# A change to a kernel

A Trainium2 kernel in Tile. Each change is traced through the code before it is run; then its result is given, and at the end why.

## The inputs

From the reference program:

~~~python
D_MODEL = 1024
BATCH = 1
SEQ = 256
DEPTH = 2
CHUNK = 128
N_SGU_GROUPS = 8
SGU_WIDTH = D_MODEL
SGU_GROUP = SGU_WIDTH // N_SGU_GROUPS
DIFF_HEAD_DIM = 64
N_DIFF_HEADS = D_MODEL // (2 * DIFF_HEAD_DIM)
DIFF_QK_WIDTH = N_DIFF_HEADS * 2 * DIFF_HEAD_DIM
DIFF_V_WIDTH = N_DIFF_HEADS * 2 * DIFF_HEAD_DIM
Q_BLOCK = 128
ROPE_THETA = 10000.0
N_BRANCH = 2
IN_WIDTH = 2 * SGU_WIDTH + 2 * DIFF_QK_WIDTH + DIFF_V_WIDTH + N_BRANCH * D_MODEL
SPLITS = [SGU_WIDTH, 2 * SGU_WIDTH, 2 * SGU_WIDTH + DIFF_QK_WIDTH,
          2 * SGU_WIDTH + 2 * DIFF_QK_WIDTH,
          2 * SGU_WIDTH + 2 * DIFF_QK_WIDTH + DIFF_V_WIDTH]
D_FF = 2816
ALPHA = (2.0 * DEPTH) ** 0.25
BETA = (8.0 * DEPTH) ** -0.25
LN_EPS = 1e-5
kernel_name = "hybrid_sgu_diffattn_macaron_deepnorm"
_drawn_inputs = setup_inputs
def setup_inputs(seed: int = 0) -> dict:
    key = jax.random.key(seed)
    ks = jax.random.split(key, 20)
    f32 = jnp.float32
    nrm = lambda k, shape, s: jax.random.normal(k, shape, f32) * s
    x = jax.random.normal(ks[0], (BATCH, SEQ, D_MODEL), f32)
    w_in = nrm(ks[1], (DEPTH, D_MODEL, IN_WIDTH), D_MODEL ** -0.5)
    gate_b = nrm(ks[2], (DEPTH, N_BRANCH, D_MODEL), 0.02)
    sgu_ln_g = 1.0 + nrm(ks[3], (DEPTH, SGU_WIDTH), 0.02)
    sgu_ln_b = nrm(ks[4], (DEPTH, SGU_WIDTH), 0.02)
    sgu_w = nrm(ks[5], (DEPTH, N_SGU_GROUPS, CHUNK, CHUNK), CHUNK ** -0.5)
    sgu_b = 1.0 + nrm(ks[6], (DEPTH, N_SGU_GROUPS, CHUNK), 0.02)
    lam = nrm(ks[7], (DEPTH, 4, DIFF_HEAD_DIM), 0.1)
    diff_ln_g = 1.0 + nrm(ks[8], (DEPTH, 2 * DIFF_HEAD_DIM), 0.02)
    w_branch = jnp.concatenate([
        nrm(ks[9], (DEPTH, 1, SGU_WIDTH, D_MODEL), BETA * SGU_WIDTH ** -0.5),
        nrm(ks[10], (DEPTH, 1, DIFF_V_WIDTH, D_MODEL), BETA * DIFF_V_WIDTH ** -0.5)], axis=1)
    w_out = nrm(ks[11], (DEPTH, D_MODEL, D_MODEL), BETA * D_MODEL ** -0.5)
    ffn_w1 = nrm(ks[12], (DEPTH, 2, D_MODEL, D_FF), D_MODEL ** -0.5)
    ffn_w3 = nrm(ks[13], (DEPTH, 2, D_MODEL, D_FF), D_MODEL ** -0.5)
    ffn_w2 = nrm(ks[14], (DEPTH, 2, D_FF, D_MODEL), BETA * D_FF ** -0.5)
    ln_g = 1.0 + nrm(ks[15], (DEPTH, 3, D_MODEL), 0.02)
    ln_b = nrm(ks[16], (DEPTH, 3, D_MODEL), 0.02)
    return {"x": x, "w_in": w_in, "gate_b": gate_b, "sgu_ln_g": sgu_ln_g,
            "sgu_ln_b": sgu_ln_b, "sgu_w": sgu_w, "sgu_b": sgu_b, "lam": lam,
            "diff_ln_g": diff_ln_g, "w_branch": w_branch, "w_out": w_out,
            "ffn_w1": ffn_w1, "ffn_w3": ffn_w3, "ffn_w2": ffn_w2,
            "ln_g": ln_g, "ln_b": ln_b}
def setup_inputs(seed=0):
    import zlib
    import numpy as np
    out = dict(_drawn_inputs(seed))
    spreads = {}
    factors = {'gate_b': 8.0,
     'sgu_ln_g': 161.768,
     'sgu_ln_b': 161.522,
     'sgu_b': 96.049,
     'lam': 3.78,
     'diff_ln_g': 33.259}
    for name, (base, spread) in spreads.items():
        noise = np.random.default_rng([zlib.crc32(name.encode()), seed]).standard_normal(out[name].shape)
        drawn = base * np.exp(spread * noise) if base else spread * noise
        out[name] = __import__('jax').numpy.asarray(drawn.astype(out[name].dtype))
    for name, factor in factors.items():
        out[name] = (out[name] * factor).astype(out[name].dtype)
    return out
~~~

## The kernel

This version passes the check below.

~~~python
import math
from contextlib import ExitStack, contextmanager, nullcontext
import numpy as np
import concourse.bass as bass
import concourse.tile as tile
from concourse import mybir
from concourse._compat import with_exitstack
from concourse.masks import make_causal_mask, make_identity
F32 = mybir.dt.float32
F32R = mybir.dt.float32r
BF16 = mybir.dt.bfloat16
I32 = mybir.dt.int32
U16 = mybir.dt.uint16
AF = mybir.ActivationFunctionType
ALU = mybir.AluOpType
AX = mybir.AxisListType
P = 128
D = 1024
T = 256
NT = T // P
KT = D // P
DEPTH = 2
DFF = 2816
FT = DFF // P
NB = 5
FB = 4 * NB
FA = FB - 4
HEADS = 8
HD = 64
GROUPS = 8
ALPHA = (2.0 * DEPTH) ** 0.25
EPS = 1e-5
CH = 2048
HC = CH // 2
NEG = -1e30
TAIL = 8
ROPE_THETA = 10000.0
STEP = 1000
WARM = 37
BIG = 3e38
RAW, HL = 4, 8
RSQRT_START = -554050368.0
def lambda_init(layer):
    return 0.8 - 0.6 * math.exp(-0.3 * layer)
@with_exitstack
def trunk(ctx, tc, x, xT, w13a, w13b, w2, wb, wqk, wu, wg, wgr, wbr, wbrr, wo, gateb, gatebr, sgug, sgub, sguwT, sgubias, lam, diffg,
          lng, lnb, lngT, lnbT, cosT, sinT, out):
    nc = tc.nc
    V, A, G, PE = nc.vector, nc.scalar, nc.gpsimd, nc.tensor
    ctx.enter_context(tc.manual_schedule(engines={mybir.EngineType.PE}))
    const = ctx.enter_context(tc.tile_pool(name="const", bufs=1))
    raw_pool = ctx.enter_context(tc.tile_pool(name="raw", bufs=RAW))
    hi_pool = ctx.enter_context(tc.tile_pool(name="hi", bufs=HL))
    lo_pool = ctx.enter_context(tc.tile_pool(name="lo", bufs=HL))
    xs = ctx.enter_context(tc.tile_pool(name="xs", bufs=2))
    act = ctx.enter_context(tc.tile_pool(name="act", bufs=26))
    res = ctx.enter_context(tc.tile_pool(name="res", bufs=2))
    tmp = ctx.enter_context(tc.tile_pool(name="tmp", bufs=2))
    small = ctx.enter_context(tc.tile_pool(name="small", bufs=3))
    psum = ctx.enter_context(tc.tile_pool(name="psum", bufs=4, space=bass.MemoryType.PSUM))
    serial = [0]
    def name(s):
        serial[0] += 1
        return f"{s}_{serial[0]}"
    def bank():
        return psum.tile([P, 512], F32, tag="main", name=name("bank"))
    def side_bank():
        return psum.tile([P, 512], F32, tag="side", name=name("sbank"))
    def slots(s, n, dtype=F32):
        return [act.tile([P, 512], dtype, tag="slot", name=name(s)) for _ in range((n + 1) // 2)]
    def view(tiles, per=2):
        return lambda k: tiles[k // per][:, (k % per) * T : (k % per + 1) * T]
    def both(k):
        return x_cat[k // 4][:, k % 4]
    def parts(f):
        return (lambda k: f(k)[:, :T]), (lambda k: f(k)[:, T:])
    def t512(s, n=3):
        return tmp.tile([P, 512], F32, tag="main", name=name(s), bufs=n)
    def s512(s, n=4):
        return tmp.tile([P, 512], F32, tag="side", name=name(s), bufs=n)
    def sm(s, n, dtype=F32, bufs=2):
        return small.tile([P, n], dtype, tag=f"{s}{n}", name=name(s), bufs=bufs)
    chunk = [0]
    def step():
        chunk[0] += 1
        tc.cur_priority = chunk[0] * STEP
    tc.cur_priority = 0
    @contextmanager
    def soon():
        was = tc.cur_priority
        tc.cur_priority = max(0, was - 2 * STEP)
        yield
        tc.cur_priority = was
    clock = [0.0]
    tasks = []
    def beat(w):
        clock[0] += w
        for task in list(tasks):
            if task[0] <= clock[0]:
                turn(task)
    def turn(task):
        try:
            task[0] = clock[0] + next(task[1])
        except StopIteration:
            tasks.remove(task)
    def beside(task, delay):
        tasks.append([clock[0] + delay, task])
    def finish_tasks():
        while tasks:
            for task in list(tasks):
                turn(task)
    gate, behind_norm, sooner = [], [None], []
    latest, added, emptied, silu, turned_by, loaded, spread = [None, None], [None], [None], [None], [None], [None], [None]
    def behind(ins):
        return tc.issue_after(ins) if ins is not None else nullcontext()
    def stream(src, width=CH, sub=HC, lent=(), after=(None, None), pool=()):
        step()
        raw = raw_pool.tile([P, CH], F32, tag="raw", name=name("raw"))
        for g in gate:
            g[0] -= 1
        while len(gate) > 1 and gate[1][0] < 0:
            gate.pop(0)
        with behind(gate[0][1] if gate and gate[0][0] < 0 else None):
            loaded[0] = nc.sync.dma_start(raw[:, :width], src).ins
        out = []
        first = sooner.pop() if sooner else latest
        for o in range(0, width, HC):
            eng = G if o // HC in pool else V
            if o // HC in lent:
                hi, lo = ([act.tile([P, 512], F32R, tag="slot", name=name(n)) for _ in range(2)] for n in ("lhi", "llo"))
                at = [(hi[j], lo[j]) for j in range(2)]
            else:
                hi = hi_pool.tile([P, HC], F32R, tag="hi", name=name("whi"))
                lo = lo_pool.tile([P, HC], F32R, tag="lo", name=name("wlo"))
                at = [(hi[:, p : p + sub], lo[:, p : p + sub]) for p in range(0, HC, sub)]
            for p, (h, w) in zip(range(0, HC, sub), at):
                r = raw[:, o + p : o + p + sub]
                with behind(first[0]):
                    A.activation(h, r, AF.Copy)
                with behind(after[o // HC] or (first[1] if eng is V else None)):
                    eng.tensor_tensor(out=w, in0=r, in1=h.bitcast(F32), op=ALU.subtract)
            out.append((hi, lo))
        return out
    def planes(v):
        return v.bitcast(U16).rearrange("p (w c) -> p w c", w=2)
    def numbers(v):
        return v.bitcast(U16).rearrange("p (c w) -> p w c", w=2)
    def parted(src, out):
        for w in range(2):
            G.tensor_copy(out=planes(out)[:, w], in_=numbers(src)[:, w])
    def moved(src, out):
        return nc.sync.dma_start(out.bitcast(U16).rearrange("p (k t) -> p k t", t=P), src.bitcast(U16),
                                 transpose=True).ins
    def joined(src, out, eng):
        for w in range(2):
            eng.tensor_copy(out=numbers(out)[:, w], in_=planes(src)[:, w])
    def transposed(src, out, via, lead, first, second, eng):
        if lead:
            yield lead
        with behind(behind_norm[0] if lead else None):
            parted(src, out)
        yield first
        with behind(loaded[0]):
            moved(out, via)
        yield second
        joined(via, out, eng)
    def split(hi, lo, src, eng=V, after=(None, None)):
        with behind(after[0]):
            a = A.activation(hi, src, AF.Copy).ins
        with behind(after[1]):
            return a, eng.tensor_tensor(out=lo, in0=src, in1=hi.bitcast(F32), op=ALU.subtract).ins
    def rsqrt(v, eps):
        ve, y = sm("ve", 1), sm("yi", 1, I32)
        V.tensor_scalar(out=ve, in0=v, scalar1=eps, scalar2=None, op0=ALU.add)
        V.tensor_scalar(out=y, in0=ve.bitcast(I32), scalar1=-0.5, scalar2=RSQRT_START, op0=ALU.mult, op1=ALU.add)
        y = y.bitcast(F32)
        for e in (-26 / 27, -8 / 9, -2 / 3):
            a, z = sm("nwa", 1), sm("nwy", 1)
            V.tensor_scalar(out=a, in0=y, scalar1=y, scalar2=ve, op0=ALU.mult, op1=ALU.mult)
            V.tensor_scalar(out=z, in0=a, scalar1=3.0 * 2.0 ** e, scalar2=y, op0=ALU.subtract, op1=ALU.mult)
            y = z
        return y
    def rsqrt4(v, scale):
        ve, y = sm("ve", 4), sm("yi", 4, I32)
        G.tensor_scalar(out=ve, in0=v, scalar1=scale, scalar2=None, op0=ALU.mult)
        G.tensor_scalar(out=y, in0=ve.bitcast(I32), scalar1=-0.5, scalar2=RSQRT_START, op0=ALU.mult, op1=ALU.add)
        y = y.bitcast(F32)
        for e in (-26 / 27, -8 / 9, -2 / 3):
            a, z = sm("nwa", 4), sm("nwy", 4)
            G.tensor_tensor(out=a, in0=y, in1=y, op=ALU.mult)
            G.tensor_tensor(out=a, in0=a, in1=ve, op=ALU.mult)
            G.tensor_scalar(out=a, in0=a, scalar1=3.0 * 2.0 ** e, scalar2=None, op0=ALU.subtract)
            G.tensor_tensor(out=z, in0=a, in1=y, op=ALU.mult)
            y = z
        return y
    def three(ps, xh, xl, w_hi, w_lo, start, stop):
        for n, (w, xx) in enumerate([(w_hi, xh), (w_lo, xh), (w_hi, xl)]):
            PE.matmul(ps, xx, w, start=start and n == 0, stop=stop and n == 2)
    def gemm_a2(srcs, xc, zs, rs=lambda: s512("r"), scale=1.0):
        b, got = [], []
        for src in srcs:
            got += stream(src)
            for hi, _ in got[-2:]:
                b.append(bank())
                for k in range(KT):
                    PE.matmul(b[-1], hi[:, k * P : (k + 1) * P], xc(k), start=k == 0, stop=False)
                beat(0.65)
        for n, (_, lo) in enumerate(got):
            s = slice(n % 2 * T, (n % 2 + 1) * T)
            if n % 2 == 0:
                r, z = rs(), zs(n // 2)
            for k in range(KT):
                PE.matmul(b[n][:, :T], lo[:, k * P : (k + 1) * P], xc(k)[:, :T], start=False, stop=k == KT - 1)
            emptied[0] = A.activation(r[:, s], b[n][:, T:], AF.Copy, scale=scale).ins
            if scale == 1.0:
                a = V.tensor_tensor(out=z[:, s], in0=b[n][:, :T], in1=r[:, s], op=ALU.add)
            else:
                a = V.scalar_tensor_tensor(out=z[:, s], in0=b[n][:, :T], scalar=scale, in1=r[:, s], op0=ALU.mult,
                                           op1=ALU.add)
            added[0] = a.ins
            beat(0.35)
            if n % 2:
                yield n // 2, z
    def rows_b(ps, t, k0, piece, xh, xl, kts, c0=0, n=512, first=0):
        hi, lo = piece
        for j in range(2):
            k, o = k0 + j, j * 512 + c0
            wh, wl = (w[j][:, c0 : c0 + n] if isinstance(w, list) else w[:, o : o + n] for w in (hi, lo))
            three(ps[:, :n], xh(k)[:, t * P : (t + 1) * P], xl(k)[:, t * P : (t + 1) * P], wh, wl,
                  k == first, k == (first - 1) % kts)
        beat(n / 1024)
    def gemm_b(src, kts, xh, xl, done, tail=4, last=()):
        blocks = [[(bank(), c, n) for c, n in (last if t else ()) or ((0, 512),)] for t in range(NT)]
        held = []
        for c in range(0, kts, 4):
            nk = min(4, kts - c)
            for i, piece in enumerate(stream(src[:, c * 512 : (c + nk) * 512], nk * 512)):
                k = c + 2 * i
                if k >= kts - tail:
                    held.append((k, piece))
                    continue
                for t in range(NT):
                    for ps, o, n in blocks[t]:
                        rows_b(ps, t, k, piece, xh, xl, kts, o, n)
        for t in range(NT):
            for ps, o, n in blocks[t]:
                for k, piece in held:
                    rows_b(ps, t, k, piece, xh, xl, kts, o, n)
                done(t, ps[:, :n], o, n)
    def gemm_b2(srcs, xh, xl, done, norm=None, second=(0, 1), each=None):
        lent, after = [()] * 4, [(None, None)] * 4
        if norm:
            lent = [(0, 1), (0,), (), ()]
            after[1:3] = (None, None if norm.front == 1 else norm.ends[0]), [norm.ends[0]] * 2
        ps = [[bank() for _ in range(2)] for _ in range(NT)]
        got = [[None] * 4 for _ in range(2)]
        for t in range(NT):
            order = second if t else (0, 1)
            for c in order:
                if norm:
                    norm.ready(t, c)
                    after[3] = [norm.ends[1]] * 2
                for m in range(2):
                    n = 2 * c + m
                    if t == 0:
                        got[m][2 * c : 2 * c + 2] = stream(srcs[m][:, c * CH : (c + 1) * CH], sub=512, lent=lent[n],
                                                           after=after[n], pool=(1,) if norm and norm.front == 1 and n == 1 else ())
                    for i in range(2 * c, 2 * c + 2):
                        rows_b(ps[t][m], t, 2 * i, got[m][i], xh, xl, KT, first=order[0] * KT // 2)
                    if each and c == order[1]:
                        each(t, m, ps[t][m])
            with behind(latest[0] if t == 0 else None):
                done(t, ps[t])
    def gemm_first(srcs, done):
        step()
        ps = [[bank() for _ in range(2)] for _ in range(NT)]
        raw = [[raw_pool.tile([P, CH], F32, tag="raw", name=name("raw")) for _ in range(2)] for _ in range(2)]
        for k0, nk in ((0, 1), (1, 1), (2, 1), (3, 1), (4, 2), (6, 2)):
            xr = slots("xraw", 2)[0][:, : nk * T]
            nc.sync.dma_start(xr, xT[:, k0 * T : (k0 + nk) * T])
            c, k = k0 // 4, k0 % 4
            if nk == 2 or k % 2 == 0:
                w = [[p.tile([P, HC], F32R, tag=n, name=name("w" + n)) for p, n in ((hi_pool, "hi"), (lo_pool, "lo"))]
                     for _ in range(2)]
            for m in range(2):
                (A if k0 + m == 0 else nc.sync).dma_start(raw[c][m][:, k * 512 : (k + nk) * 512],
                                                          srcs[m][:, k0 * 512 : (k0 + nk) * 512])
            x = x_cat[c][:, k : k + nk]
            split(x[:, :, :T], x[:, :, T:], xr.rearrange("p (k t) -> p k t", k=nk))
            ws = [[[v[:, (k + j) % 2 * 512 : (k + j) % 2 * 512 + 512] for v in w[m]] for m in range(2)]
                  for j in range(nk)]
            for j in range(nk):
                for m in range(2):
                    split(*ws[j][m], raw[c][m][:, (k + j) * 512 : (k + j + 1) * 512])
            end = k0 + nk == KT
            for ts in ((0,), (1,)) if end else ((0, 1),):
                for j in range(nk):
                    for m in range(2):
                        hi, lo = ws[j][m]
                        for y, o in ((hi, 0), (hi, T), (lo, 0)):
                            for t in ts:
                                PE.matmul(ps[t][m], x[:, j, o + t * P : o + (t + 1) * P], y,
                                          start=k0 + j == 0 and o == 0 and y is hi,
                                          stop=k0 + j == KT - 1 and y is lo)
                        beat(0.25 * len(ts))
                if end:
                    done(ts[0], ps[ts[0]])
    warm = const.tile([P, P], BF16, name="warm")
    V.memset(warm, 0.0)
    A.activation(sm("first", 1), warm[:, :1], AF.Silu)
    b = side_bank()
    for _ in range(WARM):
        PE.matmul(b[:, :P], warm, warm, start=True, stop=True)
    x_cat = [xs.tile([P, 4, 512], F32R, tag="x", name=name("x")) for _ in range(2)]
    ident = const.tile([P, P], F32, name="ident")
    make_identity(nc, ident)
    mask = const.tile([P, T], F32, name="mask")
    cos_t = const.tile([P, T], F32, name="cos_t")
    sin_t = const.tile([P, T], F32, name="sin_t")
    dgs = const.tile([P, DEPTH], F32, name="dgs")
    gbh = const.tile([P, DEPTH, 2, KT], F32, name="gbh")
    ln_g, ln_b = (const.tile([P, DEPTH, 3, KT], F32, name=n) for n in ("ln_g", "ln_b"))
    neg_lam = []
    x_tok = [res.tile([P, D], F32, tag="y", name=name("xtok")) for _ in range(NT)]
    def setup(after):
        G.memset(mask[:, :P], 0.0)
        make_causal_mask(nc, mask[:, P:], NEG)
        lam_t = s512("lam").rearrange("p (l f d) -> p l f d", l=DEPTH, f=4)
        for dst, src in ((x_tok[0], x[:P, :]), (x_tok[1], x[P:, :]), (cos_t, cosT), (sin_t, sinT), (dgs, diffg),
                         (gbh, gateb), (ln_g, lngT), (ln_b, lnbT), (lam_t, lam.partition_broadcast(P))):
            first = dst
            while len(first.shape) > 2:
                first = first[:, 0]
            V.tensor_copy(first[:, :1], after)
            G.dma_start(dst, src)
        yield 12
        with behind(added[0]):
            V.tensor_scalar(out=gbh, in0=gbh, scalar1=0.5, scalar2=None, op0=ALU.mult)
        pr = s512("lampr").rearrange("p (l f d) -> p l f d", l=DEPTH, f=4)[:, :, :2]
        for j in range(2):
            with behind(added[0]):
                V.tensor_tensor(out=pr[:, :, j], in0=lam_t[:, :, 2 * j], in1=lam_t[:, :, 2 * j + 1], op=ALU.mult)
        ls = const.tile([P, DEPTH, 2], F32, name="ls")
        V.tensor_reduce(out=ls, in_=pr, op=ALU.add, axis=AX.X)
        A.activation(ls, ls, AF.Exp)
        for l in range(DEPTH):
            nl = const.tile([P, 1], F32, name=f"neg_lam{l}")
            V.tensor_scalar(out=nl, in0=ls[:, l, 1:2], scalar1=ls[:, l, 0:1], scalar2=-lambda_init(l),
                            op0=ALU.subtract, op1=ALU.add)
            neg_lam.append(nl)
            with behind(added[0]):
                V.tensor_scalar(out=dgs[:, l : l + 1], in0=dgs[:, l : l + 1], scalar1=1.0 - lambda_init(l),
                                scalar2=None, op0=ALU.mult)
    def bc_load(src, after):
        t = res.tile([P, D], F32, tag="bc", name=name("bc"), bufs=2)
        V.tensor_copy(t[:, :1], after)
        spread[0] = G.dma_start(t, src.partition_broadcast(P)).ins
        return t
    class Norm:
        def __init__(self, l, i, scale, eps, after, last=False):
            self.scale, self.eps, self.last, self.done, self.front = scale, eps, last, set(), i
            self.ends, self.xhi, self.xlo = [None] * NT, {}, {}
            self.gT, self.bT = (v[:, l, i] for v in (ln_g, ln_b))
            self.y = x_tok
            self.group = 256 if last else 512
            self.st = [sm("st", D // self.group * 6, bufs=2) for _ in range(NT)]
            self.g, self.b = bc_load(lng[l, i], after), bc_load(lnb[l, i], after)
            if last:
                A.activation(self.g, self.g, AF.Copy, scale=-0.5)
                self.minus = s512("minus")
                A.activation(self.minus[:, :P], ident, AF.Copy, scale=-1.0)
                self.eps_t = self.minus[:, 2 * P : 2 * P + 1]
                V.memset(self.eps_t, eps)
                with behind(silu[0]):
                    A.activation(sm("first", 1), mask[:, :1], AF.Sqrt)
            else:
                self.via = []
                self.x = [xs.tile([P, 4, 512], F32R, tag="x", name=name("x")) for _ in range(2)]
        def part(self, t, c, ps):
            s = slice(c, c + ps.shape[1])
            with behind(self.xlo.get((0, 0)) if c else None):
                V.scalar_tensor_tensor(out=self.y[t][:, s], in0=self.y[t][:, s], scalar=self.scale, in1=ps,
                                       op0=ALU.mult, op1=ALU.add)
            for o in range(s.start, s.stop, self.group):
                g = o // self.group * 6
                V.bn_stats(out=self.st[t][:, g : g + 6], in_=self.y[t][:, o : o + self.group])
            if self.last and t == NT - 1 and s.stop < D:
                V.tensor_tensor(out=self.y[t][:, s], in0=self.y[t][:, s], in1=self.g[:, s], op=ALU.mult)
        def finish(self, t, waits):
            y = self.y[t]
            mv = sm("mv", 2)
            V.bn_aggr(out=mv, in_=self.st[t])
            if not self.last:
                r = rsqrt(mv[:, 1:2], self.eps)
                halves = slice(0, 512), slice(512, D)
                if t:
                    self.via += [t512("nvia") for _ in halves]
                for h in (0, 1) if t else (1, 0):
                    s = halves[h]
                    with behind(self.ends[t]):
                        self.ends[t] = V.tensor_scalar(out=y[:, s], in0=y[:, s], scalar1=mv[:, 0:1], scalar2=r,
                                                       op0=ALU.subtract, op1=ALU.mult).ins
                    if t:
                        self.ends[t] = self.plane(V, t, h, 1)
                if t == 0:
                    self.via.append(s512("nvia"))
                    for w in range(2):
                        self.ends[t] = self.plane(V, 0, 1, w)
                    beside(self.turned(waits), 0)
                else:
                    beside(self.sent(), 1.2)
                    beside(self.tokens(1), 10.8)
                return
            cuts = [slice(*c) for c in ((768, D), (512, 768), (0, 512))]
            ve, sd, r, a = (sm(n, 1) for n in ("ve", "nwy", "nwa", "nwy"))
            G.tensor_scalar(out=ve, in0=mv[:, 1:2], scalar1=self.eps, scalar2=None, op0=ALU.add)
            A.activation(sd, mv[:, 1:2], AF.Sqrt, bias=self.eps_t)
            rows = [y[:, s] for s in cuts]
            if t == NT - 1:
                rows[1:] = [side_bank()[:, : s.stop - s.start] for s in cuts[1:]]
                for b, s in zip(rows[1:], cuts[1:]):
                    PE.matmul(b, ident, y[:, s], start=True, stop=False)
                diag = self.minus[:, P : 2 * P]
                A.activation(diag, self.minus[:, :P], AF.Copy, scale=mv[:, 0:1])
                for b, s in zip(rows[1:], cuts[1:]):
                    PE.matmul(b, diag, self.g[:, s], start=False, stop=True)
            for s in cuts[: 1 if t == NT - 1 else 3]:
                V.scalar_tensor_tensor(out=y[:, s], in0=y[:, s], scalar=mv[:, 0:1], in1=self.g[:, s],
                                       op0=ALU.subtract, op1=ALU.mult)
            V.reciprocal(out=r, in_=sd)
            V.tensor_scalar(out=a, in0=r, scalar1=r, scalar2=ve, op0=ALU.mult, op1=ALU.mult)
            V.tensor_scalar(out=r, in0=a, scalar1=3.0, scalar2=r, op0=ALU.subtract, op1=ALU.mult)
            for n, (s, v) in enumerate(zip(cuts, rows)):
                V.scalar_tensor_tensor(out=y[:, s], in0=v, scalar=r, in1=self.b[:, s], op0=ALU.mult, op1=ALU.add)
                (nc.sync, A)[n % 2].dma_start(out[t * P : (t + 1) * P, s], y[:, s])
        def plane(self, eng, t, h, w):
            p, y = planes(self.via[2 * t + h - 1])[:, w], numbers(self.y[t][:, h * 512 : (h + 1) * 512])[:, w]
            return (A.activation(p, y, AF.Copy) if eng is A else eng.tensor_copy(out=p, in_=y)).ins
        def turned(self, wait):
            yield wait
            b = side_bank()
            for k in range(4):
                PE.transpose(b[:, k * P : (k + 1) * P], self.y[0][:, k * P : (k + 1) * P], ident)
            self.affine(0, 0, b, s512("xf"), (4,))
            yield 9
            yield from self.tokens(0)
        def tokens(self, t):
            with behind(added[0] if self.front else self.xlo[1, 1]):
                for v, op in ((self.g, ALU.mult), (self.b, ALU.add)):
                    V.tensor_tensor(out=self.y[t], in0=self.y[t], in1=v, op=op)
            yield 0
        def sent(self):
            two = [s512("ntwo")]
            with behind(loaded[0]):
                gate.append([3, moved(self.via[0], two[0])])
            yield 0.2
            self.affine(0, 1, self.via[0], self.via[0], (2, 2), two[0])
            with soon():
                for h in range(2):
                    self.plane(A, 1, h, 0)
            yield 0.4
            two += [s512("ntwo") for _ in range(2)]
            for h in range(2):
                last = moved(self.via[1 + h], two[1 + h])
            gate.append([2, last])
            yield 0.7
            self.affine(1, 0, self.via[1], self.via[1], (1, 1, 2), two[1])
            yield 1.7
            self.affine(1, 1, self.via[2], self.via[2], (2, 2), two[2])
        def affine(self, t, h, src, xf, pieces, two=None):
            self.done.add((t, h))
            k = 0
            with soon():
                for n in pieces:
                    if two is not None and k % 2 == 0:
                        for w in range(2):
                            i, o = planes(two)[:, w, k * P : (k + 2) * P], numbers(src)[:, w, k * P : (k + 2) * P]
                            if (t, h) == (1, 0):
                                V.tensor_copy(out=o, in_=i)
                            elif w:
                                behind_norm[0] = G.tensor_copy(out=o, in_=i).ins
                            else:
                                A.activation(o, i, AF.Copy)
                    for j in range(k, k + n):
                        s, f = slice(j * P, (j + 1) * P), slice(h * 4 + j, h * 4 + j + 1)
                        A.activation(xf[:, s], src[:, s], AF.Identity, scale=self.gT[:, f], bias=self.bT[:, f])
                    hi, lo = (self.x[h][:, k : k + n, o + t * P : o + (t + 1) * P] for o in (0, T))
                    last = split(hi, lo, xf[:, k * P : (k + n) * P].rearrange("p (k t) -> p k t", k=n),
                                 G if (t, h) == (0, 1) else V)
                    k += n
            self.xhi[t, h], self.xlo[t, h] = last
            if (t, h) == (1, 1):
                latest[:] = last
                sooner.append((self.xhi[0, 1], self.xlo[1, 0]))
        def ready(self, t, h):
            assert (t, h) in self.done, (t, h)
        def close(self):
            nonlocal x_cat
            if not self.last:
                x_cat = self.x
            return self
    def ffn(l, f, i, norm, last=False):
        xh, xl = parts(both)
        h_hi = [act.tile([P, 512], F32R, tag="slot", name=name("hhi")) for _ in range(FT // 2)]
        h_lo = [act.tile([P, 512], F32R, tag="slot", name=name("hlo")) for _ in range(FT // 2)]
        hh, hl = view(h_hi), view(h_lo)
        def front(n, wait):
            def done(t, ps):
                pool, tag = ((act, "val"), (res, "bc"))[n % 2]
                p = pool.tile([P, D], F32, tag=tag, name=name("planes"), bufs=2).rearrange("p (w c) -> p w c", w=2)
                s = p[:, 1]
                with behind(norm.xhi[1, 0] if norm and (n, t) == (0, 0) else None):
                    silu[0] = A.activation(s, ps[0], AF.Silu).ins
                added[0] = V.tensor_tensor(out=s, in0=s, in1=ps[1], op=ALU.mult).ins
                beside(turned(n, t, s, p, wait[t]), 0)
                if norm is None and (n, t) == (1, 0):
                    beside(setup(s[:, :1]), 0)
            return done
        def turned(n, t, s, p, wait):
            lead = 3.5 if n == 0 and norm else 0
            yield from transposed(s, p[:, 0], p[:, 1], lead, wait - lead, 0.6, G)
            x = p[:, 0].rearrange("p (k t) -> p k t", k=4)
            yield 0.6
            for j in range(2):
                k = (n * 4 if n < NB - 1 else FT - 4) // 2 + j
                hi, lo = (v[k].rearrange("p (k t) -> p k t", k=2)[:, :, t * P : (t + 1) * P] for v in (h_hi, h_lo))
                f = x[:, 2 * j : 2 * j + 2]
                with behind(silu[0]):
                    A.activation(hi, f, AF.Copy)
                with behind(added[0]):
                    V.tensor_tensor(out=lo, in0=f, in1=hi.bitcast(F32), op=ALU.subtract)
        for n in range(NB):
            srcs = [w13b[l, f, m * NB + n] for m in range(2)]
            if n == 0 and norm is None:
                gemm_first(srcs, front(n, (10.3, 10.3)))
            else:
                gemm_b2(srcs, xh, xl, front(n, (13.3, 10.3)), norm=norm if n == 0 else None)
        for j in range(FA, FT - 4, 2):
            for m, z in gemm_a2([w13a[l, f, j - FA + m] for m in range(2)], both, lambda m: t512("silu")):
                s = z[:, :T]
                silu[0] = A.activation(s, s, AF.Silu).ins
                V.tensor_tensor(out=s, in0=s, in1=z[:, T:], op=ALU.mult)
                split(hh(j + m), hl(j + m), s)
        ln = Norm(l, i, 2.0 * ALPHA, 4.0 * EPS, s[:, :1], last)
        gemm_b(w2[l, f, 0], FT, hh, hl, lambda t, p, c, n: ln.part(t, 0, p))
        def done(t, p, c, n):
            ln.part(t, 512 + c, p)
            if c + n == 512:
                ln.finish(t, 1.9)
        gemm_b(w2[l, f, 1], FT, hh, hl, done, tail=14, last=((0, 256), (256, 256)) if last else ())
        return ln.close()
    def mixer(l, i, norm):
        xh, xl = parts(both)
        V_, VAL_ = 0, 1
        val = [act.tile([P, 2, 512], F32, tag="val", name=name("val"), bufs=2) for _ in range(NT)]
        def got_val(t, ps):
            for h in range(2):
                with behind(norm.xhi[1, 0]):
                    A.activation(val[t][:, h], ps[h], AF.Copy)
        gemm_b2([wb[l, VAL_, 0], wb[l, VAL_, 1]], xh, xl, got_val, norm=norm)
        hb = slots("hb", 2 * KT, F32R)
        def rope(src, scale):
            (_, z), = gemm_a2([src], both, lambda m: slots("z", 2)[0], lambda: t512("r"), scale)
            sw, r = t512("swap"), slots("qk", 2)[0]
            for h in range(2):
                nc.sync.dma_start(sw[h::2, :], z[1 - h :: 2, :])
            r3, z3, s3 = (v.rearrange("p (j t) -> p j t", j=2) for v in (r, z, sw))
            c, s = (v.unsqueeze(1).to_broadcast([P, 2, T]) for v in (cos_t, sin_t))
            V.tensor_tensor(out=r3, in0=z3, in1=c, op=ALU.mult)
            turned_by[0] = G.tensor_tensor(out=s3, in0=s3, in1=s, op=ALU.mult).ins
            def rest():
                with behind(added[0]):
                    V.tensor_tensor(out=r, in0=r, in1=sw, op=ALU.add)
                yield 0
            beside(rest(), 1.55)
            return r
        def attend(hp, qT, kT):
            mx, sums = sm("mx", 8), sm("sums", 8)
            c4 = sm("c", 4)
            rc = sm("rc", 4)
            def rows(z, m, j, o, n):
                return z[m * HD : (m + 1) * HD, j * T + o : j * T + o + n]
            def scores(t):
                nk = (t + 1) * P
                banks = [side_bank() for _ in range(2)]
                for j in range(2):
                    for m in range(2):
                        PE.matmul(banks[m][:, j * nk : (j + 1) * nk], rows(qT, m, j, t * P, P), rows(kT, m, j, 0, nk),
                                  start=True, stop=True)
                return banks
            def exps(t, banks):
                nk = (t + 1) * P
                pp = []
                for m in range(2):
                    o = m * 4 + t * 2
                    p = s512("pp", 4)[:, : 2 * nk]
                    for j in range(2):
                        s, a = slice(j * nk, (j + 1) * nk), slice(o + j, o + j + 1)
                        V.tensor_tensor_reduce(out=p[:, s], in0=banks[m][:, s], in1=mask[:, T - nk :], scale=-1.0,
                                               scalar=BIG, op0=ALU.add, op1=ALU.min, accum_out=mx[:, a])
                        A.activation(p[:, s], p[:, s], AF.Exp, bias=mx[:, a], scale=-1.0, accum_out=sums[:, a])
                    pp.append(p)
                return pp
            def less(t, pp, out):
                nk = (t + 1) * P
                for j in range(2):
                    s = slice(j * nk, (j + 1) * nk)
                    V.scalar_tensor_tensor(out=out[:, s], in0=pp[1][:, s], scalar=c4[:, t * 2 + j : t * 2 + j + 1],
                                            in1=pp[0][:, s], op0=ALU.mult, op1=ALU.add)
                return out
            banks = [scores(t) for t in (1, 0)]
            second, first = exps(1, banks[0]), exps(0, banks[1])
            yield 1.2
            with behind(added[0]):
                V.reciprocal(out=rc, in_=sums[:, 4:])
            V.scalar_tensor_tensor(out=c4, in0=rc, scalar=neg_lam[l], in1=sums[:, :4], op0=ALU.mult, op1=ALU.mult)
            d1, d0, aT1 = (slots(n, 2)[0] for n in ("d", "d", "aT"))
            d0, aT0 = d0[:, :T], d0[:, T:]
            less(1, second, d1)
            less(0, first, d0)
            yield 1.7
            with behind(turned_by[0]):
                for d, a in ((d1, aT1), (d0, aT0)):
                    parted(d, a)
            yield 2
            for d, a in ((d1, aT1), (d0, aT0)):
                moved(a, d)
            yield 3.6
            with behind(emptied[0]):
                for d, a in ((d1, aT1), (d0, aT0)):
                    for w in range(2):
                        A.activation(numbers(a)[:, w], planes(d)[:, w], AF.Copy)
            yield 2 if hp else 1.5
            b = side_bank()
            for j in range(2):
                h = hp * 2 + j
                v = [val[c][:, h // 4, (h % 4) * P : (h % 4 + 1) * P] for c in range(2)]
                PE.matmul(b[:, j * P : (j + 1) * P], aT0[:, j * P : (j + 1) * P], v[0], start=True, stop=True)
                for c in range(2):
                    PE.matmul(b[:, T + j * P : T + (j + 1) * P], aT1[:, (j * 2 + c) * P : (j * 2 + c + 1) * P],
                               v[c], start=c == 0, stop=c == 1)
            on = slots("on", 2)[0]
            A.activation(on, b, AF.Copy)
            ss, s2 = sm("ss", 4), sm("s2", 4)
            A.activation(s2, sums[:, :4], AF.Square, scale=(2 * HD * EPS) ** 0.5)
            for q in range(4):
                s = slice(q * P, (q + 1) * P)
                A.activation(d1[:, s], on[:, s], AF.Square, accum_out=ss[:, q : q + 1])
            yield 0.8
            with behind(turned_by[0]):
                G.tensor_tensor(out=ss, in0=s2, in1=ss, op=ALU.add)
            r = rsqrt4(ss, 1.0 / (2 * HD))
            yield 3.6 if hp < 3 else 2.6
            for q in range(4):
                s = slice(q * P, (q + 1) * P)
                with behind(emptied[0]):
                    A.activation(on[:, s], on[:, s], AF.Copy, scale=r[:, q : q + 1])
            yield 0.4
            onT = slots("onT", 2)[0]
            parted(on, onT)
            yield 3.4 if hp < 2 else 1.4
            moved(onT, on)
            yield 1.8
            with behind(added[0]):
                joined(on, onT, V)
            yield 0.3
            dl = dgs[:, l : l + 1]
            for j in range(2):
                hi, lo = (hb[hp * 2 + j][:, o : o + T].rearrange("p (t c) -> p t c", t=NT) for o in (0, T))
                f = onT.rearrange("p (t j c) -> p j t c", t=NT, j=2)[:, j]
                with behind(emptied[0]):
                    A.activation(hi, f, AF.Copy, scale=dl)
                with behind(added[0]):
                    V.scalar_tensor_tensor(out=lo, in0=f, scalar=dl, in1=hi.bitcast(F32), op0=ALU.mult,
                                            op1=ALU.subtract)
        for hp in range(HEADS // 2):
            qT = rope(wqk[l, hp, 0], HD ** -0.5)
            kT = rope(wqk[l, hp, 1], 1.0)
            beside(attend(hp, qT, kT), 4.5 + 2.1 * hp)
            if hp == 1:
                gbias = bc_load(gatebr[l], qT[:, :1])
        gates, grow = [], []
        def gate_rows(br):
            gr = [slots("gr", 2)[0] for _ in range(NT)]
            grow.append(gr)
            def done(t, ps, c, n):
                added[0] = V.tensor_tensor(out=gr[t], in0=ps, in1=gbias[:, br * 512 : (br + 1) * 512], op=ALU.add).ins
                emptied[0] = A.activation(gr[t], gr[t], AF.Tanh, scale=0.5).ins
            gemm_b(wgr[l, br, 0], KT, xh, xl, done, tail=TAIL)
        def gate_columns(br):
            gt = slots("gate", KT // 2)
            gates.append(gt)
            for c in range(KT // 4):
                (_, b), = gemm_a2([wg[l, br, c]], both, lambda m: t512("gz"), lambda: t512("r"))
                for n in range(2):
                    s, k = slice(n * T, (n + 1) * T), KT // 2 + c * 2 + n
                    A.activation(gt[c][:, s], b[:, s], AF.Tanh, scale=0.5, bias=gbh[:, l, br, k : k + 1])
        for br in range(2):
            gate_rows(br)
            gate_columns(br)
        g_bc, b_bc = (bc_load(v[l], gates[0][0][:, :1]) for v in (sgug, sgub))
        us = []
        def u_part(gps):
            for gp in gps:
                uu = slots("u", 2)[0]
                us.append(uu)
                (_, uu), = gemm_a2([wu[l, gp]], both, lambda m: uu)
                A.activation(uu, uu, AF.Gelu)
        u_part((0, 1))
        vg = [act.tile([P, 2, 512], F32, tag="val", name=name("vg"), bufs=2) for _ in range(NT)]
        vst = [sm("vst", 12, bufs=2) for _ in range(NT)]
        for h in range(2):
            def got_v(t, ps, c, n):
                A.activation(vg[t][:, h], ps, AF.Gelu)
                V.bn_stats(out=vst[t][:, h * 6 : h * 6 + 6], in_=vg[t][:, h])
            gemm_b(wb[l, V_, h], KT, xh, xl, got_v)
        def settle():
            for t in range(NT):
                mv = sm("mv", 2)
                V.bn_aggr(out=mv, in_=vst[t])
                r = rsqrt(mv[:, 1:2], EPS)
                for h in range(2):
                    s = slice(h * 512, h * 512 + 512)
                    V.scalar_tensor_tensor(out=vg[t][:, h], in0=vg[t][:, h], scalar=mv[:, 0:1], in1=g_bc[:, s],
                                            op0=ALU.subtract, op1=ALU.mult)
                    V.scalar_tensor_tensor(out=vg[t][:, h], in0=vg[t][:, h], scalar=r, in1=b_bc[:, s],
                                            op0=ALU.mult, op1=ALU.add)
                    yield 1
        wsT, bsb = slots("wsT", 4), slots("bsb", 4)
        for h in range(2):
            s = slice(h * 512, h * 512 + 512)
            with behind(spread[0]):
                G.dma_start(wsT[h], sguwT[l][:, s])
            G.affine_select(out=wsT[h], in_=wsT[h], compare_op=ALU.is_ge, fill=0.0, base=0,
                            pattern=[[0, GROUPS // 2], [1, P]], channel_multiplier=-1)
            G.dma_start(bsb[h], sgubias[l][s].partition_broadcast(P))
        ha = slots("ha", 2 * KT, F32R)
        def spatial(gp):
            b = side_bank()
            for j in range(2):
                g = gp * 2 + j
                s = slice((g % 4) * P, (g % 4 + 1) * P)
                for t in range(NT):
                    PE.matmul(b[:, j * T + t * P : j * T + (t + 1) * P], vg[t][:, g // 4, s], wsT[g // 4][:, s],
                               start=True, stop=True)
            s1 = s512("sgu", 4)
            bias = bsb[gp // 2][:, (gp % 2) * T : (gp % 2 + 1) * T].rearrange("p (j t) -> p j t", j=2)
            for t in range(NT):
                V.tensor_tensor(out=s1.rearrange("p (j n t) -> p j n t", j=2, n=2)[:, :, t],
                                 in0=b.rearrange("p (j n t) -> p j n t", j=2, n=2)[:, :, t], in1=bias, op=ALU.add)
            V.tensor_tensor(out=s1, in0=s1, in1=us[gp], op=ALU.mult)
            for j in range(2):
                h = ha[gp * 2 + j]
                split(h[:, :T], h[:, T:], s1[:, j * T : (j + 1) * T])
            yield 0
        beside(settle(), 2.6)
        for gp in range(GROUPS // 2):
            beside(spatial(gp), 7.4 + 1.1 * gp)
        u_part((2, 3))
        m_hi, m_lo, turned_rows = [], [], [None, None]
        def branch_rows(br, h):
            def done(t, ps, c, n):
                g = grow[br][t]
                a = V.scalar_tensor_tensor(out=g, in0=g, scalar=1.0, in1=ps, op0=ALU.add, op1=ALU.mult)
                if br == 0:
                    a = V.tensor_tensor(out=g, in0=g, in1=grow[1][t], op=ALU.add)
                    beside(turned(t, g, grow[1][t]), 0)
                added[0] = a.ins
            gemm_b(wbrr[l, br, 0], KT, lambda k: h[k][:, :T], lambda k: h[k][:, T:], done, tail=8)
        def turned(t, g, p):
            if t == 0:
                parted(g, p)
            else:
                A.activation(planes(p)[:, 0], numbers(g)[:, 0], AF.Copy)
                G.tensor_copy(out=planes(p)[:, 1], in_=numbers(g)[:, 1])
            yield (3, 4.6)[t]
            with behind(loaded[0]):
                moved(p, g)
            joined(g, p, G)
            if t:
                yield 0.9
            for j in range(2):
                hi, lo = (v[j].rearrange("p (k t) -> p k t", k=2)[:, :, t * P : (t + 1) * P] for v in (m_hi, m_lo))
                f = p.rearrange("p (k t) -> p k t", k=4)[:, 2 * j : 2 * j + 2]
                with behind((settled[0] if t else emptied[0])):
                    a = A.activation(hi, f, AF.Copy)
                with behind((settled[1] if t else added[0])):
                    v = V.tensor_tensor(out=lo, in0=f, in1=hi.bitcast(F32), op=ALU.subtract)
            turned_rows[:] = a.ins, v.ins
        def branch_columns(br, h, groups):
            for cs in groups:
                for n, b in gemm_a2([wbr[l, br, c] for c in cs], lambda k: h[k], lambda m: t512("bz")):
                    g = gates[br][cs[n]]
                    V.scalar_tensor_tensor(out=g, in0=g, scalar=1.0, in1=b, op0=ALU.add, op1=ALU.mult)
                    yield cs[n], g
        branch_rows(1, hb)
        for _ in branch_columns(1, hb, ((0, 1),)):
            pass
        m_hi += slots("mhi", KT, F32R)
        m_lo += slots("mlo", KT, F32R)
        branch_rows(0, ha)
        for c, m in branch_columns(0, ha, ((0,), (1,))):
            V.tensor_tensor(out=m, in0=m, in1=gates[1][c], op=ALU.add)
            settled = split(m_hi[KT // 4 + c], m_lo[KT // 4 + c], m, after=turned_rows)
        ln = Norm(l, i, 2.0 * ALPHA, 4.0 * EPS, m[:, :1])
        gemm_b2([wo[l, 0], wo[l, 1]], view(m_hi), view(m_lo), lambda t, ps: ln.finish(t, 1.9), second=(1, 0),
                each=lambda t, h, ps: ln.part(t, h * 512, ps))
        return ln.close()
    norm = None
    for l in range(DEPTH):
        norm = ffn(l, 0, 0, norm)
        norm = mixer(l, 1, norm)
        norm = ffn(l, 1, 2, norm, last=l == DEPTH - 1)
_INS = ["x", "xT", "w13a", "w13b", "w2", "wb", "wqk", "wu", "wg", "wgr", "wbr", "wbrr", "wo", "gateb", "gatebr", "sgug",
        "sgub", "sguwT", "sgubias", "lam", "diffg", "lng", "lnb", "lngT", "lnbT", "cosT", "sinT"]
def _layout(i):
    c = np.ascontiguousarray
    L = DEPTH
    f = {k: np.asarray(v) for k, v in i.items()}
    x = f["x"].reshape(T, D)
    o = {"x": x, "xT": c(x.reshape(T, KT, P).transpose(2, 1, 0)).reshape(P, KT * T)}
    def cols(w):
        k, n = w.shape[-2:]
        w = w.reshape(*w.shape[:-2], k // P, P, n // P, P)
        a = w.ndim
        return w.transpose(*range(a - 4), a - 2, a - 3, a - 4, a - 1)
    def pairs(w):
        w = cols(w)
        lead = w.shape[:-4]
        n = w.shape[-4]
        w = w.reshape(*lead, n // 2, 2, P, KT, P)
        a = w.ndim
        return c(w.transpose(*range(a - 4), a - 3, a - 4, a - 2, a - 1)).reshape(*lead, n // 2, P, CH)
    def halves(w):
        k, n = w.shape[-2:]
        w = w.reshape(*w.shape[:-2], k // P, P, n // 512, 512)
        a = w.ndim
        w = c(w.transpose(*range(a - 4), a - 2, a - 3, a - 4, a - 1))
        return w.reshape(*w.shape[:-2], (k // P) * 512)
    w13 = f["ffn_w1"], f["ffn_w3"]
    a, b = FA * P, (FT - 4) * P
    o["w13a"] = c(np.stack([cols(w[..., a:b]) for w in w13], axis=4)).reshape(L, 2, FT - FB, P, CH)
    o["w13b"] = c(np.concatenate([halves(np.concatenate([w[..., :a], w[..., b:]], axis=-1)) for w in w13], axis=2))
    o["w2"] = halves(f["ffn_w2"])
    u, v, q, k, val, ga, gb = (f["w_in"][:, :, s * D : (s + 1) * D] for s in range(7))
    o["wb"] = np.stack([halves(w) for w in (v, val)], axis=1)
    q, k = (w.reshape(L, D, -1, 2, HD // 2).swapaxes(-1, -2).reshape(w.shape) for w in (q, k))
    o["wqk"] = np.stack([pairs(w) for w in (q, k)], axis=2)
    o["wu"] = pairs(u)
    o["wg"] = np.stack([pairs(w[..., 512:]) for w in (ga, gb)], axis=1)
    o["wgr"] = np.stack([halves(w[..., :512]) for w in (ga, gb)], axis=1)
    o["wbr"] = pairs(f["w_branch"][..., 512:])
    o["wbrr"] = halves(f["w_branch"][..., :512])
    o["gatebr"] = c(f["gate_b"].reshape(L, 2, D)[..., :512]).reshape(L, D)
    o["wo"] = halves(f["w_out"])
    o["gateb"] = c(f["gate_b"].reshape(L, 2, KT, P).transpose(3, 0, 1, 2))
    o["sgug"], o["sgub"] = f["sgu_ln_g"], f["sgu_ln_b"]
    o["sguwT"] = c(f["sgu_w"].transpose(0, 3, 1, 2)).reshape(L, P, GROUPS * P)
    o["sgubias"] = f["sgu_b"].reshape(L, GROUPS * P)
    o["lam"] = f["lam"]
    o["diffg"] = c(f["diff_ln_g"].T)
    o["lng"], o["lnb"] = f["ln_g"], f["ln_b"]
    for k in ("lng", "lnb"):
        o[k + "T"] = c(o[k].reshape(L, 3, KT, P).transpose(3, 0, 1, 2))
    inv = np.float32(ROPE_THETA) ** (-np.arange(0, HD, 2, dtype=np.float32) / np.float32(HD))
    ang = np.arange(T, dtype=np.float32)[:, None] * inv.astype(np.float32)[None, :]
    cs = np.cos(ang.astype(np.float64)).astype(np.float32).T
    sn = np.sin(ang.astype(np.float64)).astype(np.float32).T
    for k, a, b in (("cosT", cs, cs), ("sinT", -sn, sn)):
        o[k] = c(np.tile(np.stack([a, b], axis=1).reshape(HD, T), (2, 1)))
    return o
def kernel(**inputs):
    import concourse.bacc as bacc
    from concourse.bass_utils import run_bass_kernel_spmd
    arrays = _layout(inputs)
    nc = bacc.Bacc("TRN2", target_bir_lowering=False, num_devices=1)
    feed, args = {}, []
    for n in _INS:
        a = np.ascontiguousarray(arrays[n])
        feed[f"in_{n}"] = a
        args.append(nc.dram_tensor(f"in_{n}", a.shape, mybir.dt.from_np(a.dtype), kind="ExternalInput").ap())
    out = nc.dram_tensor("out_x", (T, D), F32, kind="ExternalOutput").ap()
    with tile.TileContext(nc) as tc:
        trunk(tc, *args, out)
    r = run_bass_kernel_spmd(nc, [feed], core_ids=[0])
    return r.results[0]["out_x"].reshape(1, T, D)
~~~

## The check

Each version is built for the chip and then run in the instruction-level simulator with its race detector on. The run must end, and the outputs must be finite and agree with the reference within bounds. A version can fail by a data race, a semaphore race, a deadlock, NaN or inf, wrong values, a read of memory that it has not written, or a refusal by the build. The simulator fills memory that was never written with NaN and refuses most reads of bytes that still belong to an earlier tile. Tile gives a tile its slot at its first write; tiles of one tag take their slots in the order in which the code first writes them, while other ready work may be reordered; a deadlock over slots is found when the kernel is built.

## Change 1, to the kernel above

~~~diff
--- before.py
+++ after.py
@@ -271,6 +271,26 @@
                         each(t, m, ps[t][m])
             with behind(latest[0] if t == 0 else None):
                 done(t, ps[t])
+    def gemm_two(srcs, xh, xl, done):
+        order = [(t, m) for t in range(NT) for m in range(2)]
+        ps = [[side_bank() for _ in range(2)] for _ in range(NT)]
+        got = [[None] * 4 for _ in range(2)]
+        for k in range(KT):
+            if k % 4 == 0:
+                for m in range(2):
+                    got[m][k // 2 : k // 2 + 2] = stream(srcs[m][:, k // 4 * CH : (k // 4 + 1) * CH], sub=512)
+            for p in range(4):
+                for n in range(3):
+                    for half in range(2):
+                        t, m = order[(p + 2 * half) % 4]
+                        hi, lo = (w[half * 64 : half * 64 + 64, k % 2 * 512 : k % 2 * 512 + 512] for w in got[m][k // 2])
+                        y, x = ((hi, xh), (lo, xh), (hi, xl))[n]
+                        PE.matmul(ps[t][m], x(k)[half * 64 : half * 64 + 64, t * P : (t + 1) * P], y,
+                                  start=k == 0 and n == 0 and p < 2, stop=k == KT - 1 and n == 2 and p > 1,
+                                  skip_group_check=True)
+                beat(0.25)
+        for t in range(NT):
+            done(t, ps[t])
     def gemm_first(srcs, done):
         step()
         ps = [[bank() for _ in range(2)] for _ in range(NT)]
@@ -533,6 +553,8 @@
             srcs = [w13b[l, f, m * NB + n] for m in range(2)]
             if n == 0 and norm is None:
                 gemm_first(srcs, front(n, (10.3, 10.3)))
+            elif n == 2:
+                gemm_two(srcs, xh, xl, front(n, (11.3, 11.3)))
             else:
                 gemm_b2(srcs, xh, xl, front(n, (13.3, 10.3)), norm=norm if n == 0 else None)
         for j in range(FA, FT - 4, 2):
~~~

### Trace

**Step 1. Hunks.**
- Hunk 1 adds `gemm_two`: four `side_bank()` tiles (PSUM tag "side", `bufs=4`), two 2048-column weight streams per source, matmuls over partition halves 0-63 and 64-127, `beat(0.25)` per `p`, then `done(0, ..)` and `done(1, ..)` back to back.
- Hunk 2 routes `n == 2` of every `ffn` to it, with `front(n, (11.3, 11.3))` in place of `(13.3, 10.3)`. This moves the task times of the "val" planes (act pool, `bufs=2`).

**Step 2. Shapes and weights.** At k = 0, `got[m][0:2]` is filled and at k = 4 `got[m][2:4]`. The piece is `got[m][k // 2]`, with column offset 0 or 512 inside 1024, so k = 7 reads piece 3, columns 512-1023. With no `lent`, each piece is a plain hi/lo tile, so the partition slice is legal. There are 2 x 4 pieces against `HL = 8` slots, as in `gemm_b2`. The output is 512 fp32, one bank. Both operands start at partition 0 or 64, as the rows in `scores` do. Nothing here is unwritten.

**Step 3. Accumulation flags.** `order` = (0,0),(0,1),(1,0),(1,1), called banks 0 to 3.
- p = 0: half 0 writes bank 0, half 1 writes bank 2.
- p = 1: banks 1 and 3.
- p = 2: banks 2 and 0.
- p = 3: banks 3 and 1.

`start` fires at k = 0, n = 0, p < 2: once per bank, on that bank's first matmul. `stop` fires at k = 7, n = 2, p > 1: once per bank, on the last. The sum over both halves and three products is complete.

**Step 4. Do two row tiles meet in one bank?** Bank 2 is written by half 1 at indices 1, 3, 5 of a k and by half 0 from index 12. The Trainium skill's PSUM page says different row tiles must not access one bank at the same time and leaves the separation to software. Its TensorE page says matmuls start and complete in program order. Index 12 starts after index 11, and 7, 9 and 11 share the row tile of 5, so their 512-column streams stand between. Bank 0 shows the same gap, from index 17 to the next k's index 24. An overlap is unlikely, though no semaphore separates them.

**Step 5. Side banks.** All four are held through `gemm_two`. Could another PE task ask for a fifth meanwhile? `Norm.turned` takes its bank about 1.9 beats after `finish`, within n = 0 of the next `ffn`. `attend` and `spatial` end in the mixer, and the warm-up bank is long finished. No request falls inside n = 2.

**Step 6. Lifetime of the "val" planes.** `front` picks `((act, "val"), (res, "bc"))[n % 2]`, so n = 0, 2 and 4 share "val" with `bufs=2`, one tile per t. The two tiles of n = 4 therefore need those of n = 2 released. A plane `p` of n = 2 is written by the Silu and read last in `turned`, where `f = x[:, 2 * j : 2 * j + 2]` is a view of `p[:, 0]`, read by the `hi` activation and the `lo` subtraction.

**Step 7. Clock before the change.** Count from the start of n = 2. Each `gemm_b2` has 16 `rows_b` calls of 0.5: `done(0)` at 4, `done(1)` at 8. For n = 4 the calls are at 20 and 24.
- t = 0: `parted` at 4.5; due 17.8, `moved` at 18; due 18.6, `joined` at 19; due 19.6, the hi/lo split at 20.0. That beat is inside the last `rows_b` before `done(0)` of n = 4, so the split is traced before that Silu, and `silu[0]` still names an n = 3 Silu.
- t = 1: `parted` 8.5, `moved` 19, `joined` 20, split 21. It goes behind the n = 4, t = 0 Silu, which can use the slot t = 0 released.

**Step 8. Clock after the change.** `gemm_two` runs 8 x 4 beats of 0.25, so both `done` calls come at 8. Both tasks run `parted` at 8.5 and are due at 8.5 + 11.3 = 19.8. At beat 20.0 both trace `moved`. Then n = 4 calls `done(0)`:
`silu[0] = A.activation(s, ps[0], AF.Silu).ins`
This is the first write of a third "val" tile while both slots belong to n = 2. The tasks are next due at 20.6, so `joined` is at 21.0; due 21.6, the split is at 22.0.

**Step 9. Is the late split only slow, or a cycle?** At 22.0, `with behind(silu[0]): A.activation(hi, f, AF.Copy)` runs, and `silu[0]` is now the n = 4, t = 0 Silu. `behind` is `tc.issue_after`, so on ScalarE each `hi` copy of n = 2, for t = 0 and for t = 1, must follow that Silu. The Silu needs a "val" slot. A slot is freed only after every access of an n = 2 plane, these copies included. The Silu waits for the copies and the copies are ordered after the Silu. Neither t can free a slot first, since both tasks moved to the same beats. VectorE repeats it: `behind(added[0])` puts `lo` after the n = 4 multiply, which reads the Silu's result.

**Step 10. Could rounding or another slot break the cycle?** The due time 19.8 misses the needed schedule by two whole beats, not a fraction. `bufs=2` is explicit in the tile call, so the pool's 26 does not apply. The first `ffn` has the same n = 2 to n = 4 spacing, so it is hit there already.

**Step 11. Weighing.** The cycle over the two "val" slots follows from the trace order on every schedule and should be found while the kernel is built, before any PSUM timing matters. The shared banks of two row tiles are a weaker, later risk. Whether the builder accepts `skip_group_check` with float32r half-row tiles is not shown. The forecast is a slot deadlock.

Verdict before the run: it deadlocks (chance of passing: 6 in 100).

### Result

The version deadlocked.

~~~text
DeadlockException: Deadlock detected!
Tile planes_165_1134 (needed by I-1135, InstActivation from kernel.py::533) is waiting for a slot of tag 'val' of pool 'act' (bufs=2); all of that tag's slots are held by planes_112_821, planes_113_824.
Tile bank_172_1212 (needed by I-1213, InstMatmult from kernel.py::206) is waiting for a slot of tag 'main' of pool 'psum' (bufs=4); all of that tag's slots are held by bank_141_1022, bank_142_1023, bank_143_1024, bank_144_1025.
Tile whi_204_1408 (needed by I-1410, InstActivation from kernel.py::139) is waiting for a slot of tag 'hi' of pool 'hi' (bufs=8); all of that tag's slots are held by whi_168_1204, whi_170_1208, whi_175_1234, whi_177_1238, whi_194_1336, whi_196_1340, whi_199_1374, whi_201_1378.
Tile raw_223_1546 (needed by I-1547, InstDMACopy from kernel.py::124) is waiting for a slot of tag 'raw' of pool 'raw' (bufs=4); all of that tag's slots are held by raw_203_1406, raw_208_1441, raw_213_1484, raw_218_1510.
If the tiles on a line above must be live at the same time, raise bufs= for their tag or give some of them another tag.
  line 905, in kernel: with tile.TileContext(nc) as tc:
~~~

## Trying a fix

Steps 8 and 9 found this. The message's planes_112_821 and planes_113_824 are the n = 2 planes holding both "val" slots; planes_165_1134 is the n = 4 plane that I-1135, the Silu, first writes. The bank, whi and raw lines follow. The delays (11.3, 11.3) are at fault.

~~~diff
--- before.py
+++ after.py
@@ -555,5 +555,5 @@
                 gemm_first(srcs, front(n, (10.3, 10.3)))
             elif n == 2:
-                gemm_two(srcs, xh, xl, front(n, (11.3, 11.3)))
+                gemm_two(srcs, xh, xl, front(n, (9.3, 10.3)))
             else:
                 gemm_b2(srcs, xh, xl, front(n, (13.3, 10.3)), norm=norm if n == 0 else None)
~~~

Both tasks start at 8.5. With 9.3, t = 0 moves at 18, joins at 19 and splits at 20.0, before the first n = 4 Silu. With 10.3, t = 1 splits at 21, before the second at 24. These are the old beats, so one slot frees for each Silu. The remaining risk is a fault that the deadlock hid: half-row float32r matmuls or two row tiles sharing a bank. Chance of passing: 88 in 100.

The patched version failed with a data race.

~~~text
PsumBankConflict: PSUM bank conflict (core 0): PE WRITE(sbank_90_555) and the earlier PE WRITE(sbank_90_555) both use PSUM bank 1, partitions 0-31, and nothing orders them: the earlier instruction is PE instruction #272 and engine PE is only synchronized with PE instructions through #236. PSUM collision: two Tensor Engine matmuls from different row tiles (stationary operands at SBUF partitions 64 and 0, tiling mode 64x128) write the same PSUM bank quadrant (partitions 0-127 and 0-127) without ordering. The PE array runs different row tiles of one tiling mode concurrently; on trn2 this is NRT error 1004 (PSUM_COLLISION) at 4 or more fp32 columns per matmul and silently wrong sums at 1-2 columns. Order the two with a semaphore wait, or put them on different banks. (neuron-cc's scheduler fences such pairs, in a pass concourse does not run; Tile serializes the accesses to each PSUM bank.)
[cut]
~~~

### A second try, on top of the first

The deadlock is gone and the build finished; a fault that it hid now shows, the one step 4 called unlikely. In `gemm_two`, `order[(p + 2 * half) % 4]` sends rows 0-63 and rows 64-127 of each `(t, m)` to one `side_bank()`. PE instruction #272 and the earlier write to sbank_90_555 come from stationary partitions 64 and 0, in mode 64x128, and PE is synchronized only through #236. Each k repeats the exchange in all four banks. Queue order is no ordering between row tiles. The two halves need a semaphore or separate banks. Eight banks exist: four "side" for half 0 and four "main" for half 1, free once n = 1 is read. Each then needs its own start and stop, and the halves must be added in SBUF. The rest of the message is cut.

~~~diff
--- before.py
+++ after.py
@@ -274,5 +274,5 @@
     def gemm_two(srcs, xh, xl, done):
         order = [(t, m) for t in range(NT) for m in range(2)]
-        ps = [[side_bank() for _ in range(2)] for _ in range(NT)]
+        ps = [[[b() for _ in range(2)] for _ in range(NT)] for b in (side_bank, bank)]
         got = [[None] * 4 for _ in range(2)]
         for k in range(KT):
@@ -286,10 +286,14 @@
                         hi, lo = (w[half * 64 : half * 64 + 64, k % 2 * 512 : k % 2 * 512 + 512] for w in got[m][k // 2])
                         y, x = ((hi, xh), (lo, xh), (hi, xl))[n]
-                        PE.matmul(ps[t][m], x(k)[half * 64 : half * 64 + 64, t * P : (t + 1) * P], y,
-                                  start=k == 0 and n == 0 and p < 2, stop=k == KT - 1 and n == 2 and p > 1,
+                        PE.matmul(ps[half][t][m], x(k)[half * 64 : half * 64 + 64, t * P : (t + 1) * P], y,
+                                  start=k == 0 and n == 0, stop=k == KT - 1 and n == 2,
                                   skip_group_check=True)
                 beat(0.25)
         for t in range(NT):
-            done(t, ps[t])
+            sums = [s512("half") for _ in range(2)]
+            for m in range(2):
+                A.activation(sums[m], ps[1][t][m], AF.Copy)
+                V.tensor_tensor(out=sums[m], in0=ps[0][t][m], in1=sums[m], op=ALU.add)
+            done(t, sums)
     def gemm_first(srcs, done):
         step()
~~~

Each bank now sees one row tile until its reads release it, so the exchange is gone. Each addition reads one PSUM operand. The four SBUF sums use the "side" tag with four slots; `lam_t` may hold one in the first `ffn`, and the fourth sum then waits only for the t = 0 Silu, which waits for no later write. Beats and pool sizes stay. A further hidden fault is the main risk. Chance of passing: 86 in 100.

The patched version passed the check.

The run confirms the restored task times and the split banks together, in simulation, not on a chip. The run before it, with the delays (9.3, 10.3) alone, had already passed the build without the deadlock. The patch cures both faults and keeps the half-row pairs. It gives up the free "main" banks: half 1 waits until n = 1 has been read, and four copies and additions are new. `scores` already gives each row half its own bank. The second try misassigns #272: "the earlier instruction is PE instruction #272".

## Why change 1 failed

Slots: a tile's last read must not be queued by `issue_after` behind the first write that waits for its slot. The rule comes from `bufs=2` and `tc.issue_after`. Before the change, `done(0)` at 4 with wait 13.3 traced the t = 0 split at 20.0, just before the n = 4 Silu. The cure is spacing at trace time.

Banks: two row tiles of one tiling mode may not write one bank quadrant without ordering between them. The Trainium skill's PSUM page leaves that ordering to software, and the race report says that the array runs such tiles concurrently. Distance in the queue, on which step 4 leaned, is no ordering. Before the change `gemm_b2` used all 128 rows in each matmul, so no second row tile met its banks. With `ps[half][t][m]` each bank sees one row tile until its readers release it, and the halves meet only in SBUF.

On a chip. The build stops while the instructions are being ordered, so no program exists and nothing reaches a chip.

The trace in hindsight. Steps 8 and 9 decided the first result; their times recount correctly.

Step 4 is false in its weighing, and step 11 repeats it as "a weaker, later risk": once the deadlock was gone, the shared bank failed the next run.

Step 5 is false in "within n = 0 of the next `ffn`". `Norm.turned` starts at the next beat (0.5) and takes its bank at 2.5 after `finish(0)`, still inside the closing GEMM: 3.5 beats remain in `gemm_b` with `tail=14`, 4 in the `wo` `gemm_b2`. `ready(0, 0)` also asserts this. Its conclusion stands.

The doubt in step 11 about `skip_group_check` is settled: the patched version keeps it on float32r half-row matmuls and passed.

To carry over. When a GEMM is reordered so that its per-`t` completions come together, recount when each delayed task makes its last read of a rotating tile. If that read is traced after the next user's first write and queued behind it by `issue_after`, and no other slot of the tag can come free for that write, the slots form a cycle. When a matmul is cut into row halves, give each row tile its own PSUM bank and add the halves in SBUF, or order the writes to a shared bank with a semaphore wait; queue distance does not separate them.
